# A change to a kernel

A Trainium2 kernel in Tile. Each change is traced through the code before it is run; then its result is given, and at the end why.

## The inputs

From the reference program:

~~~python
D_MODEL = 1024
BATCH = 1
SEQ = 4096
DEPTH = 1
N_MIXERS = 4
EPS = 1e-6
NEG = -1e30
BIG = 1e30
T5_BUCKETS = 32
T5_MAX_DIST = 128
ATTN_HEADS = 16
HEAD_DIM = D_MODEL // ATTN_HEADS
KV_HEADS = 4
GQA = ATTN_HEADS // KV_HEADS
Q_BLOCK = 128
SWA_WINDOW = 128
RWKV_HEAD = 64
RWKV_HEADS = D_MODEL // RWKV_HEAD
RWKV_LORA_W = 64
RWKV_LORA_A = 64
RWKV_GN_EPS = 64e-5
NSA_CMP_LEN = 32
NSA_CMP_STRIDE = 16
NSA_CMP_HIDDEN = 128
NSA_SEL_LEN = 64
NSA_TOPK = 16
NSA_WINDOW = 512
NSA_SEL_QCHUNK = 64
LRU_WIDTH = 1280
LRU_BLOCKS = 16
LRU_BLOCK = LRU_WIDTH // LRU_BLOCKS
LRU_C = 8.0
CONV_WIDTH = 4
kernel_name = "hybrid_swa_rwkv7_nsa_rglru_trunk"
~~~

The reference program's inputs, by name, type and shape:

~~~text
x: float32 [1, 4096, 1024]
t5_table: float32 [32, 16]
norm_g: float32 [1, 1024]
final_g: float32 [1024]
a_w_in: float32 [1, 1024, 2560]
a_sinks: float32 [1, 16]
a_w_out: float32 [1, 1024, 1024]
b_mu: float32 [0, 6, 1024]
b_w_in: float32 [0, 1024, 4096]
b_w0: float32 [0, 1024]
b_w1: float32 [0, 1024, 64]
b_w2: float32 [0, 64, 1024]
b_a0: float32 [0, 1024]
b_a1: float32 [0, 1024, 64]
b_a2: float32 [0, 64, 1024]
b_k_k: float32 [0, 1024]
b_k_a: float32 [0, 1024]
b_r_k: float32 [0, 16, 64]
b_lnx_w: float32 [0, 1024]
b_lnx_b: float32 [0, 1024]
b_w_out: float32 [0, 1024, 1024]
c_w_in: float32 [0, 1024, 3632]
c_cmp_pos_k: float32 [0, 32, 64]
c_cmp_k_w1: float32 [0, 2048, 128]
c_cmp_k_w2: float32 [0, 128, 64]
c_cmp_pos_v: float32 [0, 32, 64]
c_cmp_v_w1: float32 [0, 2048, 128]
c_cmp_v_w2: float32 [0, 128, 64]
c_w_out: float32 [0, 1024, 1024]
d_w_in: float32 [0, 1024, 2560]
d_conv_w: float32 [0, 4, 1280]
d_conv_b: float32 [0, 1280]
d_gate_a_w: float32 [0, 16, 80, 80]
d_gate_a_b: float32 [0, 1280]
d_gate_x_w: float32 [0, 16, 80, 80]
d_gate_x_b: float32 [0, 1280]
d_lambda: float32 [0, 1280]
d_w_out: float32 [0, 1280, 1024]
~~~

## The kernel

This version passes the check below.

~~~python
import math
from contextlib import ExitStack
import numpy as np
import concourse.bass as bass
import concourse.tile as tile
from concourse import mybir
from concourse._compat import with_exitstack
F32 = mybir.dt.float32
F16 = mybir.dt.float16
I32 = mybir.dt.int32
AF = mybir.ActivationFunctionType
OP = mybir.AluOpType
AX = mybir.AxisListType
T = 4096
D = 1024
H = 16
G = 4
HD = 64
P = 128
KC = D // P
TB = 256
NTB = T // TB
WIN = 128
BUCKETS = 32
MAX_DIST = 128
EPS = 1e-6
BIG = 1e34
SX = 2.0 ** 6
SW = 2.0 ** 6
SQ = 2.0 ** 4
SP = 2.0 ** 10
SY = 2.0 ** 2
SO = 2.0 ** 8
PROJ = SX * SW
SCORE = SQ * SQ * math.sqrt(HD)
YS = SY / (SQ * SP * 2.0 * PROJ)
def one_hot_buckets():
    exact = BUCKETS // 2
    hot = np.zeros((BUCKETS, 2 * WIN), np.float32)
    for y in range(2 * WIN):
        d = (WIN - 1 - y) % WIN
        b = d
        if d >= exact:
            b = exact + int(math.log(d / exact) / math.log(MAX_DIST / exact) * (BUCKETS - exact))
            b = min(b, BUCKETS - 1)
        hot[b, y] = 1.0
    return hot
@with_exitstack
def tile_swa_block(ctx, tc, x, t5, norm_g, final_g, w_in, sinks, w_out, hot, out):
    nc = tc.nc
    NQ, NKV = H * HD, G * HD
    const = ctx.enter_context(tc.tile_pool(name="const", bufs=1))
    work = ctx.enter_context(tc.tile_pool(name="work", bufs=1))
    psum = ctx.enter_context(tc.tile_pool(name="psum", bufs=1, space=bass.MemoryType.PSUM))
    dram = ctx.enter_context(tc.tile_pool(name="dram", bufs=1, space=bass.MemoryType.DRAM))
    def ps(tag, bufs, shape=(P, 512), dt=F32):
        return psum.tile(list(shape), dt, tag=tag, name=tag, bufs=bufs)
    gs = const.tile([P, KC], F32, name="gs")
    junk = const.tile([P, D], F16, name="junk")
    mhalf = const.tile([P, 1], F32, name="mhalf")
    nc.vector.memset(mhalf, -0.5)
    nc.scalar.activation(junk[:, 0:1], mhalf, AF.Square)
    xin = {}
    def load_x(tb, t):
        xin[tb, t] = work.tile([P, D], F32, tag="ld", name="xin", bufs=5)
        r0 = tb * TB + t * P
        nc.sync.dma_start(xin[tb, t], x[r0:r0 + P, :])
    load_x(0, 0)
    load_x(0, 1)
    nc.scalar.dma_start(gs, norm_g.rearrange("(c p) -> p c", p=P))
    GROUPS = {"q0": 0, "kv": NQ, "z0": NQ + 2 * NKV, "q1": 512, "z1": NQ + 2 * NKV + 512}
    wh = {n: const.tile([P, KC, 512], F16, name=f"wh_{n}") for n in GROUPS}
    wl = {n: const.tile([P, KC, 512], F16, name=f"wl_{n}") for n in GROUPS}
    def load_w(n, j):
        tag, bufs = (("ld", 5), ("ws", 4))[j % 2]
        st = work.tile([P, 2, 512], F32, tag=tag, name="wst", bufs=bufs)
        src = w_in[2 * j * P:(2 * j + 2) * P, GROUPS[n]:GROUPS[n] + 512]
        nc.sync.dma_start(st, src.rearrange("(c p) f -> p c f", p=P))
        return st
    def split_w(n, j, st):
        for a in range(2):
            kc = 2 * j + a
            g1 = gs[:, kc:kc + 1]
            if n[0] == "z":
                hv = wh[n][:, kc, :].rearrange("p (r g d) -> p g r d", g=2, d=HD)
                lv = wl[n][:, kc, :].rearrange("p (r g d) -> p g r d", g=2, d=HD)
                sv = st[:, a, :].rearrange("p (g r d) -> p g r d", g=2, d=HD)
                nc.scalar.activation(hv, sv, AF.Copy, scale=g1)
                for g in range(2):
                    nc.vector.scalar_tensor_tensor(lv[:, g], sv[:, g], g1, hv[:, g], op0=OP.mult, op1=OP.subtract)
            else:
                nc.scalar.activation(wh[n][:, kc, :], st[:, a, :], AF.Copy, scale=g1)
                nc.vector.scalar_tensor_tensor(wl[n][:, kc, :], st[:, a, :], g1, wh[n][:, kc, :],
                                               op0=OP.mult, op1=OP.subtract)
    STRASSEN = {
        1: (((0, 0, 1), (1, 1, 1)), ((0, 0, 1), (1, 1, 1)), ((0, 0, 1), (1, 1, 1))),
        2: (((1, 0, 1), (1, 1, 1)), ((0, 0, 1),), ((1, 0, 1), (1, 1, -1))),
        3: (((0, 0, 1),), ((0, 1, 1), (1, 1, -1)), ((0, 1, 1), (1, 1, 1))),
        4: (((1, 1, 1),), ((1, 0, 1), (0, 0, -1)), ((0, 0, 1), (1, 0, 1))),
        5: (((0, 0, 1), (0, 1, 1)), ((1, 1, 1),), ((0, 1, 1), (0, 0, -1))),
        6: (((1, 0, 1), (0, 0, -1)), ((0, 0, 1), (0, 1, 1)), ((1, 1, 1),)),
        7: (((0, 1, 1), (1, 1, -1)), ((1, 0, 1), (1, 1, 1)), ((0, 0, 1),)),
    }
    wos = {i: dram.tile([P, 4, 2, 512], F16, name=f"wos{i}") for i in STRASSEN}
    def combine(blocks, of):
        (a, b, _), *more = blocks
        if not more:
            return of(a, b)
        c, d, sign = more[0]
        s = work.tile([P, 512], F32, tag="sum", name="sum", bufs=2)
        nc.gpsimd.tensor_tensor(s, of(a, b), of(c, d), op=OP.add if sign > 0 else OP.subtract)
        return s
    def load_wo(c):
        st = []
        for gp in range(2):
            w = work.tile([P, D], F32, tag="ld", name="wst", bufs=5)
            for g in range(2):
                h = (2 * gp + g) * 4 + c
                nc.sync.dma_start(w[g * HD:(g + 1) * HD, :], w_out[h * HD:(h + 1) * HD, :])
            st.append(w)
        return st
    def split_wo(c, i, st):
        s = combine(STRASSEN[i][1], lambda gp, eh: st[gp][:, eh * 512:(eh + 1) * 512])
        w = work.tile([P, 2, 512], F16, tag="op", name="wo", bufs=4)
        nc.scalar.activation(w[:, 0], s, AF.Copy, scale=SO)
        nc.vector.scalar_tensor_tensor(w[:, 1], s, SO, w[:, 0], op0=OP.mult, op1=OP.subtract)
        nc.sync.dma_start(wos[i][:, c], w)
    ji = const.tile([P, P], I32, name="ji")
    nc.gpsimd.iota(ji, pattern=[[1, P]], base=0, channel_multiplier=-1)
    ident = const.tile([P, P], F32, name="ident")
    nc.vector.tensor_scalar(ident, ji, 0.0, None, op0=OP.is_equal)
    ident16 = const.tile([P, P], F16, name="ident16")
    nc.vector.tensor_copy(ident16, ident)
    own_m = const.tile([P, P], F16, name="own_m")
    nc.vector.tensor_scalar(own_m, ji, 0.0, None, op0=OP.is_ge)
    prev_m = const.tile([P, P], F16, name="prev_m")
    nc.vector.tensor_scalar(prev_m, ji, 0.0, None, op0=OP.is_lt)
    ij = const.tile([P, HD], I32, name="ij")
    for a in range(2):
        nc.gpsimd.iota(ij[a * HD:(a + 1) * HD], pattern=[[-1, HD]], base=0, channel_multiplier=1)
    sel = const.tile([P, HD], I32, name="sel")
    nc.vector.tensor_scalar(sel, ij, 0.0, None, op0=OP.is_ge)
    pre = const.tile([P, 2, P], F32, name="pre")
    nc.vector.memset(pre[:, 0, HD:], -BIG)
    nc.vector.memset(pre[:, 1, :HD], 0.0)
    for r in range(2):
        nc.vector.tensor_scalar(pre[:, r, r * HD:(r + 1) * HD], ij, 0.0, -BIG, op0=OP.is_lt, op1=OP.mult)
    nc.vector.tensor_scalar(gs, gs, SW, None, op0=OP.mult)
    xs = {}
    def x_norm(tb, t):
        rs = work.tile([P, 1], F32, tag="rs", name="rs", bufs=2)
        nc.scalar.activation(junk, xin[tb, t], AF.Square, accum_out=rs)
        ms = work.tile([P, 1], F32, tag="ms", name="ms", bufs=2)
        nc.vector.tensor_scalar(ms, rs, 1.0 / (D * SX * SX), EPS / (SX * SX), op0=OP.mult, op1=OP.add)
        rr = work.tile([P, 1], F32, tag="rr", name="rr", bufs=2)
        nc.gpsimd.tensor_tensor(rr, ms, mhalf, op=OP.pow)
        xs[tb, t] = rr
    def x_scale(tb, t):
        if tb:
            nc.scalar.activation(xin[tb, t], xin[tb, t], AF.Copy, scale=xs[tb, t])
        else:
            nc.vector.tensor_scalar(xin[tb, t], xin[tb, t], xs[tb, t], None, op0=OP.mult)
    xT = {}
    def x_turn(tb, j):
        p = ps("tp", 2)
        pv = p.rearrange("p (c t) -> p c t", c=2)
        for a in range(2):
            for t in range(2):
                kc = 2 * j + a
                nc.tensor.transpose(pv[:, a, t * P:(t + 1) * P], xin[tb, t][:, kc * P:(kc + 1) * P], ident)
        d = work.tile([P, 2, 2, TB], F16, tag="xT", name="xT", bufs=6)
        nc.scalar.activation(d[:, :, 0, :], pv, AF.Copy)
        nc.vector.tensor_tensor(d[:, :, 1, :], pv, d[:, :, 0, :], op=OP.subtract)
        xT[tb, j] = d
    PASSES = ((0, 0), (0, 1), (1, 0))
    def wx(n, wi, kc, c):
        return (wh, wl)[wi][n][:, kc, c * P:(c + 1) * P]
    def xx(tb, xi, kc):
        return xT[tb, kc // 2][:, kc % 2, xi, :]
    def proj_t(tb, n, c, p, a):
        k = 0
        for kc in range(KC):
            for wi, xi in PASSES:
                nc.tensor.matmul(p[:, a * TB:(a + 1) * TB], wx(n, wi, kc, c), xx(tb, xi, kc),
                                 start=k == 0, stop=k == 23)
                k += 1
    Q, K, V, Z = {}, {}, {}, {}
    def evac_q(tb, gp, b, p):
        if b == 0:
            Q[tb, gp] = work.tile([P, 4, 8, HD], F16, tag=f"q{gp}", name="q", bufs=1)
        q = Q[tb, gp]
        pv = p.rearrange("p (c s i) -> p c s i", c=2, i=HD)
        for e in range(2):
            dst = q[0:HD, :, 4 * b + e:4 * b + e + 3:2, :].rearrange("p s c i -> p c s i")
            nc.scalar.activation(dst, pv[e * HD:(e + 1) * HD], AF.Copy, scale=SQ / PROJ)
        for e in range(2):
            for c in range(2):
                h = 4 * b + 2 * c + e
                nc.vector.scalar_tensor_tensor(q[HD:, :, h, :], pv[e * HD:(e + 1) * HD, c], SQ / PROJ,
                                               q[0:HD, :, h, :], op0=OP.mult, op1=OP.subtract)
    def evac_k(tb, p):
        k = work.tile([P, 2, G, P + TB], F16, tag="k", name="k", bufs=2)
        K[tb] = k
        if tb == 0:
            nc.vector.memset(k[:, :, :, 0:P], 0.0)
        else:
            nc.vector.tensor_copy(k[:, :, :, 0:P], K[tb - 1][:, :, :, TB:])
        pv = p.rearrange("p (c t) -> p c t", c=2)
        for e in range(2):
            src = pv[e * HD:(e + 1) * HD]
            hi, lo = k[0:HD, 0, e::2, P:], k[0:HD, 1, e::2, P:]
            nc.scalar.activation(hi, src, AF.Copy, scale=SQ / PROJ)
            nc.vector.scalar_tensor_tensor(lo, src, SQ / PROJ, hi, op0=OP.mult, op1=OP.subtract)
            nc.scalar.activation(k[HD:, 0, e::2, P:], src, AF.Copy, scale=SQ / PROJ)
            nc.vector.tensor_copy(k[HD:, 1, e::2, P:], lo)
    def proj_v(tb, t, p):
        k = 0
        for kc in range(KC):
            for wi, xi in PASSES:
                nc.tensor.matmul(p[:, t * TB:(t + 1) * TB], xx(tb, xi, kc)[:, t * P:(t + 1) * P],
                                 (wh, wl)[wi]["kv"][:, kc, NKV:], start=k == 0, stop=k == 23)
                k += 1
    def evac_v(tb, p):
        v = work.tile([P, 2, 2, NKV], F16, tag="v", name="v", bufs=3)
        V[tb] = v
        pv = p.rearrange("p (t f) -> p t f", t=2)
        nc.scalar.activation(v[:, :, 0, :], pv, AF.Copy, scale=SQ / PROJ)
        nc.vector.scalar_tensor_tensor(v[:, :, 1, :], pv, SQ / PROJ, v[:, :, 0, :], op0=OP.mult, op1=OP.subtract)
    def evac_z(tb, gp, b, p):
        if b == 0:
            Z[tb, gp] = work.tile([P, 4, TB], F32, tag=f"z{gp}", name="z", bufs=1)
        z = Z[tb, gp][:, 2 * b:2 * b + 2, :].rearrange("p c t -> p (c t)")
        nc.scalar.activation(z, p, AF.Tanh, scale=0.5 / PROJ)
        nc.vector.scalar_tensor_tensor(z, z, 1.0, p, op0=OP.add, op1=OP.mult)
    bias = const.tile([P, H // 2, HD + P], F32, name="bias")
    sink = const.tile([P, G, 2, 2], F32, name="sink")
    gf = const.tile([P, D], F32, name="gf")
    def make_bias():
        th = const.tile([BUCKETS, H], F32, name="th")
        nc.sync.dma_start(th, t5)
        hb = const.tile([BUCKETS, 2 * WIN], F32, name="hb")
        nc.sync.dma_start(hb, hot)
        s1 = const.tile([P, H], F32, name="s1")
        nc.sync.dma_start(s1, bass.AP(tensor=sinks.tensor, offset=sinks.offset, ap=[[0, P], [1, H]]))
        pe = ps("tp", 2)
        nc.tensor.matmul(pe[:H, :2 * WIN], th, hb, start=True, stop=True)
        row = const.tile([H, 2 * WIN], F32, name="row")
        nc.vector.tensor_scalar(row, pe[:H, :2 * WIN], SCORE, None, op0=OP.mult)
        scr = dram.tile([H, HD, 2 * WIN], F32, name="scr")
        nc.sync.dma_start(scr, row[:, None, :].to_broadcast([H, HD, 2 * WIN]))
        for e in range(2):
            src = bass.AP(tensor=scr.tensor, offset=scr.offset + e * HD * 2 * WIN + HD - 1,
                          ap=[[2 * WIN - 1, HD], [2 * HD * 2 * WIN, H // 2], [1, HD + P]])
            nc.sync.dma_start(bias[e * HD:(e + 1) * HD], src)
        nc.sync.dma_start(gf, bass.AP(tensor=final_g.tensor, offset=final_g.offset, ap=[[0, P], [1, D]]))
        s4 = s1.rearrange("p (g c e) -> p g c e", g=G, c=2)
        for e in range(2):
            for r in range(2):
                nc.vector.tensor_scalar(sink[e * HD:(e + 1) * HD, :, r, :], s4[e * HD:(e + 1) * HD, :, :, e], SCORE,
                                        None, op0=OP.mult)
    class Pair:
        def __init__(self, tb, gp, t):
            self.tb, self.gp, self.t = tb, gp, t
            self.first = tb == 0 and t == 0
            self.s, self.c, self.m, self.l, self.es, self.ph, self.po, self.pp = ({} for _ in range(8))
        def scores(self, e, r):
            g = 2 * self.gp + e
            q, k = Q[self.tb, self.gp], K[self.tb]
            s = ps("s", 2, (P, 2, 256))
            for hp in range(2):
                lhs = q[:, 2 * self.t + r, 4 * e + 2 * hp:4 * e + 2 * hp + 2, :].rearrange("p h i -> p (h i)")
                for hl in range(2):
                    if r == 0:
                        rhs = k[:, hl, g, self.t * P:self.t * P + 3 * HD]
                    else:
                        a = k[:, hl, g, self.t * P + 3 * HD:self.t * P + 4 * HD]
                        rhs = bass.AP(tensor=a.tensor, offset=a.offset, ap=[a.ap[0], [-HD, 3], [1, HD]])
                    nc.tensor.matmul(s[:, hp, 0:3 * HD], lhs, rhs, start=hl == 0, stop=hl == 1)
            self.s[e, r] = s
        def post(self, e, r):
            g, s = 2 * self.gp + e, self.s.pop((e, r))
            if r == 0:
                self.c[e] = work.tile([P, 4, P], F32, tag="c", name="c", bufs=2)
                self.m[e] = work.tile([P, 4], F32, tag="m", name="m", bufs=3)
            dst, src = (s[:, :, 0:HD], s[:, :, 2 * HD:3 * HD]) if r == 0 else (s[:, :, 2 * HD:3 * HD], s[:, :, 0:HD])
            nc.vector.copy_predicated(dst, sel[:, None, :].to_broadcast([P, 2, HD]), src)
            for hp in range(2):
                u = 2 * r + hp
                b = bias[:, 2 * g + hp, (1 - r) * HD:(1 - r) * HD + P]
                sv = s[:, hp, r * HD:r * HD + P]
                cu = self.c[e][:, u, :]
                if self.first:
                    nc.vector.tensor_tensor(cu, sv, b, op=OP.add)
                    sv, b = cu, pre[:, r, :]
                nc.vector.tensor_tensor_reduce(out=cu, in0=sv, in1=b, scale=1.0, scalar=-3e38, op0=OP.add,
                                               op1=OP.max, accum_out=self.m[e][:, u:u + 1])
        def exps(self, e):
            g = 2 * self.gp + e
            sk = sink[:, g].rearrange("p r c -> p (r c)")
            mx = work.tile([P, 4], F32, tag="mx", name="mx", bufs=3)
            nc.vector.tensor_tensor(mx, self.m[e], sk, op=OP.max)
            nm = work.tile([P, 4], F32, tag="nm", name="nm", bufs=3)
            nc.vector.tensor_scalar(nm, mx, -1.0 / SCORE, None, op0=OP.mult)
            dd = work.tile([P, 4], F32, tag="dd", name="dd", bufs=3)
            nc.vector.tensor_tensor(dd, sk, mx, op=OP.subtract)
            self.l[e] = work.tile([P, 4], F32, tag="l", name="l", bufs=3)
            for u in range(4):
                cu = self.c[e][:, u, :]
                nc.scalar.activation(cu, cu, AF.Exp, bias=nm[:, u:u + 1], scale=1.0 / SCORE,
                                     accum_out=self.l[e][:, u:u + 1])
            es = work.tile([P, 4], F32, tag="es", name="es", bufs=3)
            nc.scalar.activation(es, dd, AF.Exp, scale=1.0 / SCORE)
            self.es[e] = es
        def halves(self, e):
            ls = work.tile([P, 4], F32, tag="ls", name="ls", bufs=3)
            nc.vector.tensor_tensor(ls, self.l[e], self.es[e], op=OP.add)
            rl = work.tile([P, 4], F32, tag="rl", name="rl", bufs=3)
            nc.vector.reciprocal(rl, ls)
            c = self.c[e]
            nc.vector.tensor_tensor(c, c, rl[:, :, None].to_broadcast([P, 4, P]), op=OP.mult)
            ph = work.tile([P, 2, 4, P], F16, tag="ph", name="ph", bufs=2)
            nc.scalar.activation(ph[:, 0], c, AF.Copy, scale=SP)
            nc.vector.scalar_tensor_tensor(ph[:, 1].rearrange("p u j -> p (u j)"), c.rearrange("p u j -> p (u j)"), SP,
                                           ph[:, 0].rearrange("p u j -> p (u j)"), op0=OP.mult, op1=OP.subtract)
            self.ph[e] = ph
        def turn(self, e):
            p = ps("tp", 2).bitcast(F16).rearrange("p (l h q) -> p l h q", l=2, h=4)
            for l in range(2):
                for u in range(4):
                    r, hp = divmod(u, 2)
                    nc.tensor.transpose(p[:, l, 2 * hp:2 * hp + 2, r * HD:(r + 1) * HD], self.ph[e][:, l, u, :], ident16)
            self.po[e] = work.tile([P, 8, P], F16, tag=f"po{e}", name="po", bufs=1)
            p8 = p.rearrange("p l h q -> p (l h) q")
            nc.vector.tensor_tensor(self.po[e], p8, own_m[:, None, :].to_broadcast([P, 8, P]), op=OP.mult)
            if not self.first:
                self.pp[e] = work.tile([P, 8, P], F16, tag=f"pp{e}", name="pp", bufs=1)
                nc.vector.tensor_tensor(self.pp[e], p8, prev_m[:, None, :].to_broadcast([P, 8, P]), op=OP.mult)
        def values(self):
            o = ps("o", 1)
            tb, t = self.tb, self.t
            todo = [(self.po, V[tb], t)]
            if not self.first:
                todo.append((self.pp, V[tb] if t else V[tb - 1], 1 - t))
            n = 3 * len(todo)
            k = 0
            for w, v, vt in todo:
                for vi, pi in PASSES:
                    for e in range(2):
                        g = 2 * self.gp + e
                        nc.tensor.matmul(o[e * HD:(e + 1) * HD, :], v[:, vt, vi, g * HD:(g + 1) * HD],
                                         w[e][:, 4 * pi:4 * pi + 4, :].rearrange("p h q -> p (h q)"),
                                         start=k == 0, stop=k == n - 1)
                    k += 1
            self.o = o
        def gate(self):
            y = work.tile([P, 512], F32, tag=f"y{self.gp}{self.t}", name="y", bufs=1)
            z = Z[self.tb, self.gp][:, :, self.t * P:(self.t + 1) * P]
            nc.vector.scalar_tensor_tensor(y.rearrange("p (h q) -> p h q", h=4),
                                           self.o.rearrange("p (h q) -> p h q", h=4), YS, z, op0=OP.mult, op1=OP.mult)
            Y[self.tb, self.t, self.gp] = y
    Y = {}
    R = {}
    def load_r(tb, t):
        R[tb, t] = work.tile([P, D], F32, tag="ld", name="res", bufs=5)
        r0 = tb * TB + t * P
        nc.sync.dma_start(R[tb, t], x[r0:r0 + P, :])
    YO, WO = {}, {}
    def load_s(i):
        for j in range(2):
            WO[i, j] = work.tile([P, 2, 2, 512], F16, tag="ws", name="ws", bufs=4)
            nc.sync.dma_start(WO[i, j], wos[i][:, 2 * j:2 * j + 2])
    def split_y(tb, i):
        s = combine(STRASSEN[i][0], lambda t, gp: Y[tb, t, gp])
        YO[i] = work.tile([P, 2, 512], F16, tag="op", name="yo", bufs=4)
        nc.scalar.activation(YO[i][:, 0], s, AF.Copy)
        nc.vector.tensor_tensor(YO[i][:, 1], s, YO[i][:, 0], op=OP.subtract)
    def product(i, p):
        k = 0
        for c in range(4):
            for wi, yi in PASSES:
                nc.tensor.matmul(p, YO[i][:, yi, c * P:(c + 1) * P], WO[i, c // 2][:, c % 2, wi, :],
                                 start=k == 0, stop=k == 11)
                k += 1
    def add_product(tb, i, p):
        (t, eh, _), *more = STRASSEN[i][2]
        r = R[tb, t][:, eh * 512:(eh + 1) * 512]
        if more:
            m = work.tile([P, 512], F32, tag="mc", name="mc", bufs=2)
            nc.scalar.activation(m, p, AF.Copy, scale=1.0 / (SY * SO))
        nc.vector.scalar_tensor_tensor(r, p, 1.0 / (SY * SO), r, op0=OP.mult, op1=OP.add)
        if more:
            t, eh, sign = more[0]
            r = R[tb, t][:, eh * 512:(eh + 1) * 512]
            nc.gpsimd.tensor_tensor(r, r, m, op=OP.add if sign > 0 else OP.subtract)
    def out_norm(tb, t):
        r = R[tb, t]
        ss = work.tile([P, 1], F32, tag="ss", name="ss", bufs=2)
        nc.scalar.activation(junk, r, AF.Square, accum_out=ss)
        ms = work.tile([P, 1], F32, tag="oms", name="oms", bufs=2)
        nc.vector.tensor_scalar(ms, ss, 1.0 / D, EPS, op0=OP.mult, op1=OP.add)
        rr = work.tile([P, 1], F32, tag="orr", name="orr", bufs=2)
        nc.gpsimd.tensor_tensor(rr, ms, mhalf, op=OP.pow)
        R[tb, t, "rr"] = rr
    def out_store(tb, t):
        r = R[tb, t]
        nc.vector.scalar_tensor_tensor(r, r, R[tb, t, "rr"], gf, op0=OP.mult, op1=OP.mult)
        r0 = tb * TB + t * P
        nc.sync.dma_start(out[r0:r0 + P, :], r)
    SLOTS = 28
    total = SLOTS * (NTB + 1) + 24
    first = [[] for _ in range(total)]
    before = [[] for _ in range(total)]
    main = [[] for _ in range(total)]
    after = [[] for _ in range(total)]
    def at(where, s, f, *a):
        where[s].append(lambda: f(*a))
    banks = {}
    def filler(s, key, f, evac):
        def go(a):
            if a == 0:
                banks[key] = ps("pj", 3)
            f(banks[key], a)
        at(main, s[0], go, 0)
        at(main, s[1], go, 1)
        at(before, s[1] + 1, lambda: evac(banks.pop(key)))
    def whole(s, f, evac):
        def go():
            banks[s] = ps("pj", 3)
            f(banks[s])
        at(main, s, go)
        at(before, s + 1, lambda: evac(banks.pop(s)))
    PLAN = {"q0": (0, 2), "k": (4,), "v": (6,), "z0": (8, 10), "q1": (14, 17), "z1": (20, 23),
            "pairs": (14, 21, 28, 35), "out": {6: 40, 3: 41, 2: 44, 5: 47, 1: 50, 4: 53, 7: 54}, "res": 36}
    LAST = {"q0": (0, 2), "k": (4,), "v": (6,), "q1": (8, 10), "z0": (12, 14), "z1": (23, 25),
            "pairs": (11, 15, 19, 23), "out": {3: 27, 6: 28, 2: 30, 4: 31, 1: 32, 5: 34, 7: 35}, "res": 27}
    FIRST = dict(PLAN, out={6:45,3:46,2:47,5:49,1:50,4:53,7:54})
    NEXT_TO_LAST = dict(PLAN, out={6: 44, 3: 45, 2: 46, 4: 47, 1: 48, 5: 49, 7: 50})
    for tb in range(NTB):
        s0 = SLOTS * tb
        plan = {0: FIRST, NTB - 1: LAST, NTB - 2: NEXT_TO_LAST}.get(tb, PLAN)
        def two(n, f, evac):
            for b, s in enumerate(plan[n]):
                filler((s0 + s, s0 + s + 1), (n, tb, b), lambda p, a, b=b: f(b, p, a), lambda p, b=b: evac(b, p))
        for gp in range(2):
            q, z = f"q{gp}", f"z{gp}"
            two(q, lambda b, p, a, tb=tb, q=q: proj_t(tb, q, 2 * b + a, p, a),
                lambda b, p, tb=tb, gp=gp: evac_q(tb, gp, b, p))
            two(z, lambda b, p, a, tb=tb, z=z: proj_t(tb, z, 2 * b + a, p, a),
                lambda b, p, tb=tb, gp=gp: evac_z(tb, gp, b, p))
        two("k", lambda b, p, a, tb=tb: proj_t(tb, "kv", a, p, a), lambda b, p, tb=tb: evac_k(tb, p))
        two("v", lambda b, p, a, tb=tb: proj_v(tb, a, p), lambda b, p, tb=tb: evac_v(tb, p))
        for (gp, t), s in zip(((0, 0), (0, 1), (1, 1), (1, 0)), plan["pairs"]):
            pr = Pair(tb, gp, t)
            s += s0
            for i in range(4):
                at(after, s + i, pr.scores, *divmod(i, 2))
                at(first, s + i + 1, pr.post, *divmod(i, 2))
            at(first, s + 2, pr.exps, 0)
            at(first, s + 3, pr.halves, 0)
            at(first, s + 4, pr.exps, 1)
            at(first, s + 5, pr.halves, 1)
            at(first, s + 5, pr.turn, 0)
            at(first, s + 7, pr.turn, 1)
            at(first, s + 9, pr.values)
            at(first, s + 9, pr.gate)
        for i, s in plan["out"].items():
            s += s0
            at(before, s - 5, load_s, i)
            at(before, s - 2, split_y, tb, i)
            whole(s, lambda p, i=i: product(i, p), lambda p, i=i, tb=tb: add_product(tb, i, p))
        s = s0 + max(plan["out"].values()) + 1
        for t in range(2):
            at(before, s0 + plan["res"], load_r, tb, t)
            at(before, s, out_norm, tb, 1 - t)
            at(before, s + 1, out_store, tb, 1 - t)
        if tb + 1 < NTB:
            for t in range(2):
                at(before, s0 + (10 if tb else 4), load_x, tb + 1, t)
                at(before, s0 + (12 if tb else 9), x_norm, tb + 1, t)
                at(before, s0 + (14 if tb else 10), x_scale, tb + 1, t)
            for j in range(4):
                at(before, s0 + (18, 19, 25, 27)[j], x_turn, tb + 1, j)
    order = [(n, j) for n in ("q0", "kv", "z0", "q1", "z1") for j in range(4)]
    for t in range(2):
        x_norm(0, t)
        x_scale(0, t)
    staged = [(n, j, load_w(n, j)) for n, j in order[:3]]
    for j in range(4):
        x_turn(0, j)
    for n, j, w in staged:
        split_w(n, j, w)
    for n, j in order[3:8]:
        split_w(n, j, load_w(n, j))
    for i, (n, j) in enumerate(order[8:]):
        at(before, 1 + i, lambda n=n, j=j: split_w(n, j, load_w(n, j)))
    at(before, 4, make_bias)
    wo = {}
    for c in range(4):
        at(before, 20 + 5 * c, lambda c=c: wo.update({c: load_wo(c)}))
        for i in STRASSEN:
            at(before, 20 + 1 + 5 * c + i // 2, lambda c=c, i=i: split_wo(c, i, wo[c]))
    for s in range(total):
        for fs in (first[s], before[s], main[s], after[s]):
            for f in fs:
                f()
_INS = ["x", "t5_table", "norm_g", "final_g", "a_w_in", "a_sinks", "a_w_out"]
def kernel(**inputs):
    import concourse.bacc as bacc
    from concourse.bass_utils import run_bass_kernel_spmd
    nc = bacc.Bacc("TRN2", target_bir_lowering=False, num_devices=1, dynamic_dma_scratch_size=1024)
    arrays, args = {}, []
    def give(name, a):
        a = np.ascontiguousarray(a)
        arrays[name] = a
        args.append(nc.dram_tensor(name, a.shape, mybir.dt.from_np(a.dtype), kind="ExternalInput").ap())
    shapes = {"x": (T, D), "norm_g": (D,), "a_w_in": (D, -1), "a_sinks": (H,), "a_w_out": (D, D)}
    for n in _INS:
        a = np.asarray(inputs[n])
        give(f"in_{n}", a.reshape(shapes[n]) if n in shapes else a)
    give("in_hot", one_hot_buckets())
    args.append(nc.dram_tensor("out_0", (T, D), F32, kind="ExternalOutput").ap())
    with tile.TileContext(nc, schedule_with_timeline_sim=True) as tc:
        tile_swa_block(tc, *args)
    r = run_bass_kernel_spmd(nc, [arrays], core_ids=[0])
    return np.asarray(r.results[0]["out_0"]).reshape(1, T, D)
~~~

## The check

Each version is built for the chip and then run in the instruction-level simulator with its race detector on. The run must end, and the outputs must be finite and agree with the reference within bounds. A version can fail by a data race, a semaphore race, a deadlock, NaN or inf, wrong values, a read of memory that it has not written, or a refusal by the build. The simulator fills memory that was never written with NaN and refuses most reads of bytes that still belong to an earlier tile. Tile gives a tile its slot at its first write; tiles of one tag take their slots in the order in which the code first writes them, while other ready work may be reordered; a deadlock over slots is found when the kernel is built. The race detector takes semaphore waits and drains, with what follows from them, as order. Queue order serves between TensorE's matmuls and transposes, except in the row-tile case below; on another engine it does not order a compute instruction's write after an earlier compute instruction's read, whatever the distance. It also counts as data races, when nothing orders them, two engines on one PSUM bank and 32-partition quadrant, reads included; two matmuls from different row tiles of one tiling mode into one bank and quadrant; and two Pool instructions in which different Q7 cores both read or both write the same 16 partitions, the cores being counted from each operand's start partition. A wait on an engine's compute instruction covers its earlier compute instructions. Most reads of SBUF or PSUM bytes last written under another tensor's name are refused, padding included.

## Change 1, to the kernel above

~~~diff
--- before.py
+++ after.py
@@ -433,7 +433,7 @@
             "pairs": (14, 21, 28, 35), "out": {6: 40, 3: 41, 2: 44, 5: 47, 1: 50, 4: 53, 7: 54}, "res": 36}
     LAST = {"q0": (0, 2), "k": (4,), "v": (6,), "q1": (8, 10), "z0": (12, 14), "z1": (23, 25),
             "pairs": (11, 15, 19, 23), "out": {3: 27, 6: 28, 2: 30, 4: 31, 1: 32, 5: 34, 7: 35}, "res": 27}
-    FIRST = dict(PLAN, out={6:45,3:46,2:47,5:49,1:50,4:53,7:54})
+    FIRST = dict(PLAN, out={6:50,3:51,2:52,5:53,1:54,4:55,7:56})
     NEXT_TO_LAST = dict(PLAN, out={6: 44, 3: 45, 2: 46, 4: 47, 1: 48, 5: 49, 7: 50})
     for tb in range(NTB):
         s0 = SLOTS * tb
@@ -496,9 +496,9 @@
     at(before, 4, make_bias)
     wo = {}
     for c in range(4):
-        at(before, 20 + 5 * c, lambda c=c: wo.update({c: load_wo(c)}))
+        at(before, 26 + 5 * c, lambda c=c: wo.update({c: load_wo(c)}))
         for i in STRASSEN:
-            at(before, 20 + 1 + 5 * c + i // 2, lambda c=c, i=i: split_wo(c, i, wo[c]))
+            at(before, 26 + 1 + 5 * c + i // 2, lambda c=c, i=i: split_wo(c, i, wo[c]))
     for s in range(total):
         for fs in (first[s], before[s], main[s], after[s]):
             for f in fs:
~~~

### Trace

1. The hunks, in order.
 - `FIRST` `out` goes from `{6:45,3:46,2:47,5:49,1:50,4:53,7:54}` to `{6:50,3:51,2:52,5:53,1:54,4:55,7:56}`. For block 0 this moves `load_s` (tag "ws", DRAM `wos`), `split_y` (tags "sum", "op"), `product` (tag "pj"), `add_product`, `out_norm` and `out_store`.
 - `load_wo(c)` moves from 20+5c to 26+5c (tag "ld").
 - `split_wo(c, i)` moves from 21+5c+i//2 to 27+5c+i//2 (tags "sum", "op", writes of `wos[i][:, c]`).

2. New block 0 times.
 - `load_s` at s-5: 6→45, 3→46, 2→47, 5→48, 1→49, 4→50, 7→51.
 - `split_y` at s-2: 48, 49, 50, 51, 52, 53, 54.
 - Largest out slot 56, so `out_norm` falls at 57 and `out_store` at 58.
 - The index limit is `total` = 28·17+24 = 500, so no list index is exceeded.

3. New weight times.
 - `load_wo`: 26, 31, 36, 41.
 - `split_wo(0, i)`: 27 (i=1), 28 (2, 3), 29 (4, 5), 30 (6, 7).
 - `split_wo(3, i)`: 42 (1), 43 (2, 3), 44 (4, 5), 45 (6, 7).

4. Is each `wos[i]` fully written before `load_s(i)`? i=3: 43 against 46. i=2: 43 against 47. i=5: 44 against 48. i=1: 42 against 49. i=4: 44 against 50. i=7: 45 against 51. These six close. i=6 has 45 against 45, so the order inside one list decides.

5. Order in `before[45]`. `at` appends. `at(before, s - 5, load_s, i)` runs in the `for tb` loop, while `at(before, 26 + 1 + 5 * c + i // 2, ...)` stands after that loop. The final loop calls `for f in fs` in append order. Thus `load_s(6)` is issued before `split_wo(3, 6)`. In the old code the pair was 39 against 40, so the write came first.

6. What does that read take? `load_s(6)` with j=0 reads `wos[6][:, 0:2]`, written at 30 and 35. With j=1 it reads `wos[6][:, 2:4]`: c=2 was written at 40, but c=3 is written only by `nc.sync.dma_start(wos[i][:, c], w)` in `split_wo(3, 6)`, traced later. Tile derives dependencies from earlier accesses, so the later write waits on the read, never the reverse. `wos[6]` has its own DRAM tile with bufs=1, and no other line writes it. Quarter c=3, a [128, 2, 512] fp16 region, is unwritten when read.

7. Does the ld ring lock up first, at build? Requests in order: R, R (36), wo2 twice (36), xin(2) twice (38), wo3 twice (41), over 5 slots. R is held until 58; xin(2) until `x_turn(2, 3)` at 55. So the second wo3 tile must wait for xin(2), while product 3 needs it.

8. Does `x_turn(2, 3)` depend on product 3? xT has 6 bufs: the evacuation of `x_turn(2, 2)` needs an xT(1) tile, held until z1 of block 1, whose second bank follows product 3 in "pj". So that tp bank stays full. The other tp bank goes to `turn` at 54, evacuated to po0 and pp0, freed by `values` at 51; that needs only the "o" bank freed by `gate` at 44. `x_turn(2, 3)` can then transpose from xin(2) into this bank without any xT tile. xin(2) is released, wo3 loads, and the chain goes on. No cycle is shown; the margin is thin.

9. Other tags. "ws" with 4 slots holds `load_s(6)` and `load_s(3)`; `load_s(2)` waits for product 6. "sum" and "op" order all `split_wo(3, *)` at up to 45 before `split_y(6)` at 48. Y tiles of block 1 wait for the later `split_y`, which needs only block 0 values. These close.

10. Consequence of step 6. `product(6)` uses `WO[6, 1]` with c%2=1 for c=3, so unwritten bytes would feed its matmuls and reach R(0, 1). The simulator fills such bytes with NaN, and the read itself precedes any product. An ordering race is not the form, since read and write are tracked as write-after-read.

11. Forecast: the read of `wos[6][:, 3]` before its only write is certain from the trace order, whatever the schedule; a slot deadlock is only possible. A read of never-written memory is expected first, with NaN as its next sign if the copy itself were let through.

Verdict before the run: it reads memory that it has not written, or goes out of bounds (chance of passing: 3 in 100).

### Result

The version produced NaN or inf.

~~~text
NonfiniteError: wos6_91 has 131072 nan elements, 50%
~~~

## Trying a fix

Steps 5 and 6 found it: `load_s(6)` precedes `split_wo(3, 6)` in `before[45]`. The 131072 NaNs are quarter c=3 of `wos6_91`, 128·2·512, half of the 262144 elements read from `wos[6][:, 2:4]`. The split must be issued before slot 45.

~~~diff
--- before.py
+++ after.py
@@ -499,5 +499,5 @@
         at(before, 26 + 5 * c, lambda c=c: wo.update({c: load_wo(c)}))
         for i in STRASSEN:
-            at(before, 26 + 1 + 5 * c + i // 2, lambda c=c, i=i: split_wo(c, i, wo[c]))
+            at(before, 26 + 5 * c + i // 2, lambda c=c, i=i: split_wo(c, i, wo[c]))
     for s in range(total):
         for fs in (first[s], before[s], main[s], after[s]):
~~~

Splits for c=3 now fall at 41 to 44, before the first load at 45. At 41 `load_wo(3)` is appended before `split_wo(3, 1)`, so `wo[3]` exists. The order of "ld" tiles is unchanged. The new risk is that product 6 now waits for the last weights; `x_turn(2, 3)` can still free a slot through the other "tp" bank, because the turn at 54 needs no product. A deadlock remains possible but unlikely. Chance of passing: 85 in 100.

The patched version passed the check.

The pass confirms that the order in `before[45]` was the fault and that slots 41 to 44 leave no slot deadlock; the patched version was not run on a chip. It cures the fault, giving up one slot of the delay of every `split_wo`. "The split must be issued before slot 45" is too strong: being appended ahead of `load_s(6)` in that list would do, as would exchanging 6 and 3 in `FIRST`. "The new risk is that product 6 now waits for the last weights" is false: product 6 already waited for them in the failing version, because `split_y(6)` takes its "sum" and "op" tiles after those of every `split_wo(3, i)`. What the patch adds is that `load_s(6)` itself waits for `split_wo(3, 6)`.

## Why change 1 failed

The deciding rule is that the access traced first comes first: Tile takes dependencies from earlier accesses, so a write traced after a read waits for it. The rule is Tile's, and the order comes from the append order of the lists. Before the change a full slot between write and load protected the pair.

A chip would be harmed (not run): by the code, the copy would take whatever bytes lie in that DRAM quarter and feed them to product 6.

The trace in hindsight. Steps 5 and 6 decided it. The check reported it as NaN in `wos6`, the sign that step 11 put second.

Step 9 is false in "which needs only block 0 values". `split_y` also takes an "op" slot, of which there are 4, so `split_y` for 1, 4 and 7 waits for products 6, 3 and 2. All three products wait for the wo3 weights in both versions, since every `split_y` takes its "op" tile after those of `split_wo(3, i)`. Step 8's chain does not rest on this, since `values` at 51 needs no y tile.

The result settles the slot doubt of steps 7 and 8 for the failing version, which was built and reached the simulator; the pass settles it for the patched version.

To carry over. When a change moves a producer and a consumer of a tile in a slot table, compare their slots for every index. Where two are equal, find which list runs first or, within one list, which was appended first.
